# A change to a kernel

A Trainium2 kernel in raw Bass. Each change is traced through the code before it is run; then its result is given, and at the end why.

## The inputs

From the reference program:

~~~python
D_MODEL = 1024
BATCH = 1
SEQ = 256
DEPTH = 2
CHUNK = 64
Q_BLOCK = 128
NORM_EPS = 1e-6
N_MIXERS = 2
N_GDN_LAYERS = (DEPTH + 1) // 2
N_MLA_LAYERS = DEPTH // 2
GDN_K_HEADS = D_MODEL // 128
GDN_V_HEADS = 2 * GDN_K_HEADS
GDN_HEAD_K = 128
GDN_HEAD_V = 128
GDN_CONV = 4
GDN_KEY_DIM = GDN_K_HEADS * GDN_HEAD_K
GDN_VAL_DIM = GDN_V_HEADS * GDN_HEAD_V
GDN_CONV_DIM = 2 * GDN_KEY_DIM + GDN_VAL_DIM
GDN_IN_DIM = GDN_CONV_DIM + GDN_VAL_DIM + 2 * GDN_V_HEADS
MLA_HEADS = D_MODEL // 128
MLA_Q_RANK = 3 * D_MODEL // 8
MLA_KV_RANK = D_MODEL // 4
MLA_NOPE = 128
MLA_ROPE = 64
MLA_V = 128
MLA_IN_DIM = MLA_Q_RANK + MLA_KV_RANK + MLA_ROPE
ROPE_BASE = 10000.0
D_FF = -(-8 * D_MODEL // (3 * 256)) * 256
HEAD_DIM = 64
ROPE_THETA = 10000.0
BLOCK = 128
NEG_INF = -1e30
DA_HEADS = D_MODEL // (2 * HEAD_DIM)
DA_QK = DA_HEADS * 2 * HEAD_DIM
DA_V = DA_HEADS * 2 * HEAD_DIM
WINDOW = 128
SW_HEADS = D_MODEL // HEAD_DIM
SW_KV_HEADS = 4
SW_GROUP = SW_HEADS // SW_KV_HEADS
def setup_inputs(seed=0):
    out = dict(first_inputs(seed))
    for name, value in second_inputs(seed + 1).items():
        if name != "x":
            out[name + "_2"] = value
    return out
def setup_inputs(seed=0):
    import zlib
    import numpy as np
    out = dict(_drawn_inputs(seed))
    spreads = {}
    factors = {'gdn_out_norm': 2.866,
     'mla_q_norm': 8.0,
     'mla_kv_norm': 6.503,
     'ffn_norm_2': 3.323,
     'da_q_norm_2': 5.159,
     'da_k_norm_2': 5.117,
     'da_subln_2': 3.762,
     'kv_norm_2': 8.0,
     'k_norm_2': 8.0,
     'sw_q_norm_2': 8.0,
     'sw_sinks_2': 24.132}
    for name, (base, spread) in spreads.items():
        noise = np.random.default_rng([zlib.crc32(name.encode()), seed]).standard_normal(out[name].shape)
        drawn = base * np.exp(spread * noise) if base else spread * noise
        out[name] = __import__('jax').numpy.asarray(drawn.astype(out[name].dtype))
    for name, factor in factors.items():
        out[name] = (out[name] * factor).astype(out[name].dtype)
    return out
~~~

## The kernel

This version passes the check below. Parts that the changes do not touch are left out, as marked.

~~~python
from contextlib import ExitStack
import math
import concourse.bass as bass
from concourse import mybir
# ... lines 5 to 10 stand in the diff
P = 128
SEQ = 256
T = SEQ // P
D = 1024
# ... lines 15 to 17 left out
HALF = 512
# ... lines 19 to 24 left out
TAPS = 4
GH = 4
GROUPS = VH // GH
GA = GH // 2
# ... lines 29 to 31 left out
LH, NOPE, ROPE = 8, 128, 64
QR, KVR = 384, 256
LAT = QR + KVR + ROPE
HD = 64
DA_HEADS, SW_HEADS, SW_KV = 8, 16, 4
# ... lines 37 to 63 left out
class Signals:
    def __init__(self, sem):
# ... lines 66 to 77 left out
        self.dve_step = sem("dve_step")
# ... lines 79 to 108 left out
        self.sums = sem("sums")
# ... lines 110 to 113 left out
        self.ffn_act = sem("ffn_act")
        self.conv_done = sem("conv_done")
# ... lines 116 to 121 stand in the diff
        self.ba_abs = sem("ba_abs")
        self.ba_act = sem("ba_act")
# ... lines 124 to 156 left out
        self.o_psum = sem("o_psum")
# ... lines 158 to 172 left out
        self.v_ready = sem("v_ready")
        self.qr_ready = sem("qr_ready")
        self.da_copied = sem("da_copied")
# ... lines 176 to 182 left out
        self.sw_copied = sem("sw_copied")
# ... lines 184 to 186 left out
class Projection:
    def __init__(self, first, nk):
        self.first, self.nk, self.pieces = first, nk, nk
class FeedForward:
    def __init__(self, f, gu, down):
        self.f, self.gu, self.down = f, gu, down
class Transposes:
    def __init__(self, fills, banks, base, splits):
# ... lines 195 to 204 stand in the diff
        self.pT_psum = sem(f"{name}_pT_psum")
        self.pT = sem(f"{name}_pT")
        self.o_psum = sem(f"{name}_o_psum")
        self.end = sem(f"{name}_end")
class Chain:
    def __init__(self, eng, sem):
        self.eng, self.sem, self.n, self.turn = eng, sem, 0, 0
# ... lines 212 to 215 left out
    def wait(self):
        self.eng.wait_ge(self.sem, self.turn + self.n)
    def begin(self, i, per):
        self.start, self.per = self.n, per
        self.turn = i * per
    def end(self, times):
        assert self.n - self.start == self.per, (self.n - self.start, self.per)
        self.n = self.start + times * self.per
        self.turn = 0
def program(nc, a, out):
    with ExitStack() as ctx:
        def sb(name, cols, dt=F32, rows=P):
            return ctx.enter_context(nc.sbuf_tensor(name, [rows, cols], dt))
# ... lines 229 to 235 stand in the diff
        w_low = [sb(f"w_low{i}", SLOT, F32R) for i in range(SPLIT)]
        hT = sb("hT", 2 * KC * SEQ, F32R)[:, :].rearrange("p (a k n) -> p a k n", a=2, k=KC)
        with ExitStack() as under:
            arena = under.enter_context(nc.sbuf_tensor("arena", [P, 12288], F32))
        parts = sb("parts", 12288, F32R)
        work = sb("work", 11648)
        consts = sb("consts", N_CONST)
        gains = sb("gains", N_GAINS)
        convw = sb("convw", P)
# ... lines 245 to 250 stand in the diff
            return vectors[:, at:at + n]
        gfin, lam_row, alog, dtb, sinks = (vector(n) for n in ("final_norm", "da_lambda_2", "gdn_a_log", "gdn_dt_bias", "sw_sinks_2"))
        def view(region, at, *shape):
            n = 1
            for d in shape:
                n *= d
            flat = region[:, at:at + n]
            names = "abcd"[:len(shape)]
            if len(shape) == 1:
                return flat
            return flat.rearrange(f"p ({' '.join(names)}) -> p {' '.join(names)}",
                                  **{c: d for c, d in zip(names[1:], shape[1:])})
        def const(name):
            at, cols = CONST[name]
            return consts[:, at:at + cols]
        ident, ones = const("ident"), const("ones")
# ... lines 267 to 270 left out
        def cell(cols):
            at = cells[0]
            cells[0] += cols
            assert cells[0] <= 1024
            return small[:, at:at + cols]
        hn = view(arena, 8192, T, D)
        ssq, inv, rstd = cell(T), cell(T), cell(T)
        ssq_y, rs, rs_x, rs_y = cell(T), cell(T), cell(T), cell(T)
# ... lines 279 to 372 left out
        oss, oss_root = ([cell(T * GH) for _ in range(2)] for _ in range(2))
        l_cat = view(arena, 0, T, LAT)
        l_kr2 = view(arena, 1408, T, 2, ROPE)
        l_krT = view(arena, 1664, SEQ)
# ... lines 377 to 408 stand in the diff
        warm = cell(8)
        seed = cell(32)
        posf = cell(4)
        rotary = view(work, 11264, 3, 2 * T, 32)
# ... lines 413 to 442 left out
        def piece_slot(slots, n):
            k, cols, _ = pieces[n]
# ... lines 445 to 451 left out
        def quads(flat):
            return flat.rearrange("p (k n) -> p k n", k=4)
# ... lines 454 to 477 left out
        def add_transposes(fills, banks):
            base = sum(len(c.fills) for c in calls)
            split = len(fills[0][1][0][0].shape) == 3
            call = Transposes(fills, banks, base, sum(len(c.fills) for c in calls if c.splits >= 0) if split else -1)
            calls.append(call)
            return call
        def emptied(eng, g):
            eng.wait_ge(s.tp_a if g % 2 else s.tp_v, g // 2 + 1)
        def transposed(eng, call):
            end = call.base + len(call.fills) - 1
            emptied(eng, end)
            if end:
                emptied(eng, end - 1)
# ... lines 491 to 501 left out
        def empty_banks(eng, call, odd):
            for n, (_, outs) in enumerate(call.fills):
                g = call.base + n
                bank = B[call.banks[n % len(call.banks)]]
                if call.splits >= 0:
                    if odd:
                        eng.wait_ge(s.tp_psum, g + 1)
                        for dst, col, n_cols, by in outs:
                            last = nc.scalar.activation(dst[:, 0, :], bank[:, col:col + n_cols], ACT.Copy,
                                                        scale=1.0 if by is None else by)
# ... lines 512 to 523 left out
                for dst, col, n_cols, by in outs:
                    src = bank[:, col:col + n_cols]
# ... lines 526 to 530 left out
        def pair_fills(source, dst, tiles, by=None):
            fills = []
            for f in range(0, tiles, 2):
                ins = [(source(t, f + q), q * SEQ + t * P) for q in range(2) for t in range(T)]
                to = (dst[:, :, f:f + 2, :].rearrange("p a f n -> p a (f n)") if len(dst.shape) == 4
                      else dst[:, f:f + 2, :].rearrange("p f n -> p (f n)"))
                fills.append((ins, [(to, 0, HALF, by)]))
            return fills
        def norm_fills(k):
            name, row = NORM_GAINS[k]
            fills = []
            for b in range(KC // 2):
                ins = [(hn[:, t, (2 * b + q) * P:(2 * b + q + 1) * P], q * SEQ + t * P) for q in range(2) for t in range(T)]
                outs = [(hT[:, :, 2 * b + q, :], q * SEQ, SEQ, gain(name, row + 2 * b + q)) for q in range(2)]
                fills.append((ins, outs))
            return fills
# ... lines 547 to 566 stand in the diff
        def scale_outputs(tt, t):
            at = at_o[:, t, :].rearrange("p (g n) -> p g n", n=128)
            return tt(at, at, chunk_stat(0, 8)[:, t, :].unsqueeze(2).to_broadcast([P, 8, 128]), ALU.mult)
# ... lines 570 to 576 left out
        def rotate_chunk(own, tt, src, dst, pairs=halves_of, table=1):
# ... lines 578 to 588 left out
        def _(sp):
# ... lines 590 to 604 left out
        def _(pe):
            mm = nc.tensor.matmul
# ... lines 607 to 656 left out
            def turned(v):
                return lambda b, n, t: v[:, b, n, t * P:(t + 1) * P]
# ... lines 659 to 853 left out
            def ffn(F, k, after=None):
                at = F.f * GU * T
                def bank(c, t):
# ... lines 857 to 891 left out
                def hidden_in(n):
                    if n == 2:
                        turn_hidden(GU - 1)
                    if n % 2 == 0:
# ... lines 896 to 935 stand in the diff
            nc.tensor.transpose(B[1][:, 0:P], work[:, P:2 * P], ident).then_inc(s.table_psum, 1)
# ... lines 937 to 951 left out
            mm(B[4][:, T * VH:T * VH + VH], ones, gl[:, 0, :], start=True, stop=True).then_inc(s.gcum_psum, 1)
# ... lines 953 to 1022 left out
            fill_banks(pe, tp_qr)
# ... lines 1024 to 1034 stand in the diff
            ffn(ffns[1], 3, 5)
            by_tokens(a_da, HALF, lambda t: B[t], k=5)
            for c in range(1, 6):
                by_tokens(a_da + 4 * c, HALF, lambda t: B[(2 * c + t) % 8],
                          lambda t: c >= 4 and pe.wait_ge(s.da_copied, 2 * c + t - 7))
            pe.wait_ge(s.da_copied, 12)
# ... lines 1041 to 1049 stand in the diff
            transposed(pe, tp_do)
            projection(a_dout, turned(at_oT), 6)
            ffn(ffns[2], 6, 7)
            by_tokens(a_swq, HALF, lambda t: B[t], k=7)
            by_tokens(a_swq + 4, HALF, lambda t: B[2 + t])
            pe.wait_ge(s.kv_lo, 4)
            by_tokens(a_kv, HALF, lambda t: B[t], lambda t: pe.wait_ge(s.sw_copied, t + 1), src=hT2)
            pe.wait_ge(s.sw_copied, 6)
# ... lines 1058 to 1067 stand in the diff
            ffn(ffns[3], 8)
        @block.scalar
        def _(act):
            f = nc.scalar.activation
            own = Chain(act, s.act_step)
            def norm0():
                f(warm[:, 0:1], seed[:, 8:9], ACT.Sqrt)
                for t in range(T):
                    act.wait_ge(s.x_loaded, 16)
                    f(hn[:, t, :], x[:, t, :], ACT.Square, accum_out=ssq[:, t:t + 1]).then_inc(s.sq_done, 1)
# ... lines 1078 to 1081 left out
                    f(hn[:, t, 0:cols], x[:, t, 0:cols], ACT.Copy, scale=rstd[:, t:t + 1]).then_inc(s.hn_a, 1)
                empty_banks(act, tp_norm0, 1)
            def turned_high(k, t):
                for h in range(2):
                    act.wait_ge(s.xg_ready, 4 * TURN[k] + 2 * t + h + 1)
                    f(turned_tiles(hT, 0, t, h), quads(xg[:, t, h, :]), ACT.Copy).then_inc(s.h_hi, 1)
# ... lines 1088 to 1095 left out
            def projection(pr, k, done=0):
                end = pr.first + pr.pieces
# ... lines 1098 to 1107 left out
            def ffn(F, k, after=None):
                at = F.f * GU * T
                def gate(c):
                    for t in range(T):
# ... lines 1112 to 1115 left out
                        f(sg[:, c % 2, t, :], B[2 * (c % 2) + t][:, 0:256], ACT.Silu, scale=rs[:, t:t + 1]).then_inc(s.ffn_sg, 1)
                def high(c):
                    for t in range(T):
                        act.wait_ge(s.ffn_tp, at + 2 * c + t + 1)
                        f(aT[:, 0, 2 * c:2 * c + 2, t * P:(t + 1) * P], pairs(B[2 * (c % 2) + t][:, 0:256]),
                          ACT.Copy).then_inc(s.ffn_hi, 1)
                for c in range(GU + 1):
# ... lines 1123 to 1130 left out
                        high(c - 1)
                    if c < GU:
# ... lines 1133 to 1157 stand in the diff
            for n in range(SPLIT):
                split_high(act, n)
# ... lines 1160 to 1171 left out
            def tap(i):
# ... lines 1173 to 1175 left out
                f(cv[:, i % 4, :], B[6 + i % 2][:, 0:SEQ], ACT.Copy,
                  scale=cw[:, TAPS - 1, channel(i):channel(i) + 1]).then_inc(s.tap_done, 1)
# ... lines 1178 to 1193 left out
            def gate_diff(g):
                act.wait_ge(s.gb_psum, g + 1)
                for t in range(T):
                    for h in range(GH):
                        n = g * GH + h
                        last = f(g_d[:, t, h, :], B[(4 if g else 0) + t][:, h * P:(h + 1) * P], ACT.Relu, scale=-1.0,
                                 bias=gcum[:, t, n:n + 1])
# ... lines 1201 to 1369 left out
            for n in range(24):
# ... lines 1371 to 1378 left out
                used(act, a_da + n)
                banks = [B[(2 * c + t) % 8] for t in range(T)]
# ... lines 1381 to 1390 stand in the diff
            empty_banks(act, tp_do, 1)
            projection(a_dout, 6)
            ffn(ffns[2], 6, 7)
            for t in range(T):
                for h in range(2):
                    act.wait_ge(s.xkv_ready, 2 * t + h + 1)
                    f(turned_tiles(hT2, 0, t, h), quads(xg[:, t, h, :]), ACT.Copy).then_inc(s.kv_hi, 1)
            for n in range(12):
# ... lines 1399 to 1407 left out
                banks = [B[(2 * c + t) % 4] for t in range(T)]
                squared(c, lambda t: banks[t], 256 if c == 2 else HALF, 5)
                for t in range(T):
# ... lines 1411 to 1422 stand in the diff
        @block.vector
        def _(dve):
            v = nc.vector
            own = Chain(dve, s.dve_step)
            ts, tt, stt = v.tensor_scalar, v.tensor_tensor, v.scalar_tensor_tensor
            def norm0():
                for t in range(T):
# ... lines 1430 to 1432 left out
                    v.reciprocal(inv[:, t:t + 1], inv[:, t:t + 1]).then_inc(s.inv_done, 1)
                dve.wait_ge(s.rstd_done, 2)
                ts(hn[:, 1, HALF:D], x[:, 1, HALF:D], rstd[:, 1:2], None, ALU.mult).then_inc(s.hn_v, 1)
                empty_banks(dve, tp_norm0, 0)
            def residual(pr, t, done):
                if t == 0:
                    dve.wait_ge(s.sums, PROJECTIONS.index(pr.first) + 1)
# ... lines 1440 to 1495 left out
            def projection(pr, k, done=0):
                end = pr.first + pr.pieces
# ... lines 1498 to 1513 left out
            def ffn(F, k, after=None):
                at = F.f * GU * T
                def product(c):
                    for t in range(T):
                        dve.wait_ge(s.ffn_sg, at + 2 * c + t + 1)
                        g = sg[:, c % 2, t, :]
                        stt(g, B[2 * (c % 2) + t][:, 256:512], rs[:, t:t + 1], g, ALU.mult, ALU.mult).then_inc(s.ffn_prod, 1)
                def low(c):
                    for t in range(T):
                        dve.wait_ge(s.ffn_hi, at + 2 * c + t + 1)
                        hi, lo = (aT[:, b, 2 * c:2 * c + 2, t * P:(t + 1) * P] for b in range(2))
                        tt(lo, pairs(B[2 * (c % 2) + t][:, 0:256]), hi.bitcast(F32), ALU.subtract).then_inc(s.ffn_act, 1)
                for c in range(GU + 1):
# ... lines 1527 to 1532 left out
                        low(c - 1)
                    if c < GU:
# ... lines 1535 to 1573 stand in the diff
                own(ts(chunk_stat(c, n), chunk_stat(c, n), 1.0 / d, EPS, ALU.mult, ALU.add))
                own.wait()
                v.reciprocal(chunk_stat(c, n), chunk_stat(c, n)).then_inc(s.hss_inv, 1)
# ... lines 1577 to 1579 left out
            def rotate(x1, x2, o1, o2, table, t, n):
# ... lines 1581 to 1586 left out
                own(tt(o1, m[0], m[1], ALU.subtract))
                own(tt(o2, m[2], m[3], ALU.add))
                own.wait()
# ... lines 1590 to 1599 stand in the diff
            own(v.tensor_copy(gains[:, :], B[0][:, 0:N_GAINS]))
            own.wait()
            sub = gain("da_subln_2", 0)
            ts(sub, sub, 1.0 - LAMBDA_INIT, None, ALU.mult).then_inc(s.table_ready, 1)
# ... lines 1604 to 1607 left out
            def conv(i):
                n = channel(i)
                bank, c = B[6 + i % 2], cv[:, i % 4, :]
# ... lines 1611 to 1622 left out
            def scales(g):
                u = g % 2
                sums, y = kq_ssq[u], kq_root[u]
# ... lines 1626 to 1770 left out
            for g in range(GROUPS):
# ... lines 1772 to 1804 left out
                dve.wait_ge(s.o_psum, g * 2 + 1)
                rq = [per_head(q_inv[g % 2][:, t * GA:(t + 1) * GA], 2 * GD) for t in range(T)]
                tt(pairs(gd_o[g][:, 0, :]), pairs(B[2][:, :]), rq[0], ALU.mult)
                dve.wait_ge(s.o_psum, g * 2 + 2)
# ... lines 1809 to 1817 left out
            for n in range(6):
                split_low(dve, a_gout.first + n + SPLIT)
# ... lines 1820 to 1825 stand in the diff
            dve.wait_ge(s.lat_copied, 4)
            for t in range(T):
                kr = l_cat[:, t, QR + KVR:LAT].rearrange("p (n two) -> p two n", two=2)
# ... lines 1829 to 1835 left out
            v.reciprocal(lss, lss).then_inc(s.lss_inv, 1)
# ... lines 1837 to 1845 left out
            for n in range(6):
                split_low(dve, a_qup + n + SPLIT)
# ... lines 1848 to 1868 stand in the diff
                if n % 4 == 3 and c < 4:
                    dve.wait_ge(s.da_copied, 2 * c + 2)
                    lengths(c, qk_sq[:, c % 2, :, :], 8, HD)
# ... lines 1872 to 1888 stand in the diff
            own.wait()
            own(ts(chunk_stat(0, 8), chunk_stat(0, 8), 1.0 / 128, EPS, ALU.mult, ALU.add))
            own.wait()
            v.reciprocal(chunk_stat(0, 8), chunk_stat(0, 8)).then_inc(s.hss_inv, 1)
# ... lines 1893 to 1901 left out
            for t in range(T):
                for h in range(2):
                    tt(quads(xg[:, t, h, :]), quads(B[4 + 2 * t + h][:, :]), kv_gain(h), ALU.mult).then_inc(s.xkv_ready, 1)
            for t in range(T):
                for h in range(2):
# ... lines 1907 to 1912 stand in the diff
                if n % 4 == 3:
                    dve.wait_ge(s.sw_copied, 2 * c + 2)
# ... lines 1915 to 1924 left out
            dve.wait_ge(s.qk_roped, 6)
            own(rotate_chunk(own, tt, w_k, w_k2[:, :, :, 0, :]))
# ... lines 1927 to 1940 stand in the diff
        @block.gpsimd
        def _(pool):
            gp = nc.gpsimd
            own = Chain(pool, s.pool_step)
            ts, tt, copy = gp.tensor_scalar, gp.tensor_tensor, gp.tensor_copy
# ... lines 1946 to 1965 left out
            own(ts(m1, m1, -ROUND, -2 * math.pi, ALU.add, ALU.mult))
            own.wait()
            own(tt(turn_, turn_, m1, ALU.add))
# ... lines 1969 to 1986 stand in the diff
                    wide = gain_.shape[1]
                    at = groups(chunks[c], wide)
                    own(tt(at, at, gain_.unsqueeze(1).unsqueeze(1).to_broadcast([P, T, HALF // wide, wide]), ALU.mult))
                    own.wait()
                    at = groups(chunks[c])
# ... lines 1992 to 2006 stand in the diff
def constants():
# ... lines 2008 to 2011 left out
        at, cols = CONST[name]
# ... lines 2013 to 2050 left out
~~~

## The check

Each version is built for the chip and then run in the instruction-level simulator with its race detector on. The run must end, and the outputs must be finite and agree with the reference within bounds. A version can fail by a data race, a semaphore race, a deadlock, NaN or inf, wrong values, a read of memory that it has not written, or a refusal by the build. The simulator fills memory that was never written with NaN and refuses most reads of bytes that still belong to an earlier tile.

## Change 1, to the kernel above

~~~diff
--- before.py
+++ after.py
@@ -5,6 +5,7 @@
 F32 = mybir.dt.float32
 F32R = mybir.dt.float32r
 I32 = mybir.dt.int32
+BF16 = mybir.dt.bfloat16
 ALU = mybir.AluOpType
 ACT = mybir.ActivationFunctionType
 AX_X = mybir.AxisListType.X
@@ -116,6 +117,7 @@
         self.silu_done = sem("silu_done")
         self.tap_done = sem("tap_done")
         self.z_silu = sem("z_silu")
+        self.shades_ready = sem("shades_ready")
         self.mask_psum = sem("mask_psum")
         self.mask_ready = sem("mask_ready")
         self.ba_copied = sem("ba_copied")
@@ -195,10 +197,8 @@
         self.fills, self.banks, self.base = fills, banks, base
         self.splits = splits
 class Rounds:
-    def __init__(self, sem, name, rounds, scale, mask, dv, steps):
-        self.rounds, self.scale, self.mask, self.dv = rounds, scale, mask, dv
-        self.steps = steps
-        self.staged = sem(f"{name}_staged")
+    def __init__(self, sem, name, rounds, scale, masks, dv):
+        self.rounds, self.scale, self.masks, self.dv = rounds, scale, masks, dv
         self.scores = sem(f"{name}_scores")
         self.max = sem(f"{name}_max")
         self.exps = sem(f"{name}_exps")
@@ -229,7 +229,8 @@
         def sem(name):
             return ctx.enter_context(nc.semaphore(name))
         s = Signals(sem)
-        B = [ctx.enter_context(nc.psum_tensor(f"bank{i}", [P, HALF], F32)) for i in range(8)]
+        psum = ctx.enter_context(nc.psum_tensor("psum", [P, 8 * HALF], F32))
+        B = [psum[:, i * HALF:(i + 1) * HALF] for i in range(8)]
         ring = [sb(f"ring{i}", SLOT) for i in range(RING)]
         x = sb("x", T * D)[:, :].rearrange("p (t d) -> p t d", t=T)
         w_high = [sb(f"w_high{i}", SLOT, F32R) for i in range(SPLIT)]
@@ -245,6 +246,8 @@
         vectors = sb("vectors", N_VECTORS)
         small = sb("small", 1024)
         posi = sb("posi", 4, I32)
+        shades = sb("shades", 4 * P, BF16)
+        ident_b, shade_mla, shade_causal, shade_window = (shades[:, n * P:(n + 1) * P] for n in range(4))
         rope = sb("rope", 2 * 2 * T * 32)[:, :].rearrange("p (b f t n) -> p b f t n", b=2, f=2, t=T)
         def vector(name):
             at, n = VECTOR_AT[name]
@@ -377,32 +380,31 @@
         l_qr = view(arena, 1920, T, LH, ROPE)
         l_qnT = view(arena, 2944, LH, SEQ)
         l_knT = view(arena, 4992, LH, SEQ)
-        l_v = view(arena, 7040, T, LH * 128)
-        l_cqT = view(parts, 9088, 2, QR // P, SEQ)
-        l_ckvT = view(parts, 10624, 2, KVR // P, SEQ)
+        l_v = view(arena, 7040, T, LH, 129)
+        l_cqT = view(parts, 9104, 2, QR // P, SEQ)
+        l_ckvT = view(parts, 10640, 2, KVR // P, SEQ)
         l_squares = view(work, 2048, T, QR + KVR)
         l_qrT = view(work, 7936, LH // 2, SEQ)
         lss = cell(2 * T)
         at_o = view(work, 0, T, D)
         at_oT = view(parts, 0, 2, 8, SEQ)
-        at_q = view(work, 4096, 2, 2, SEQ)
-        at_qr = view(work, 5120, 2, SEQ)
-        at_k = at_qr
         at_s = view(work, 5632, 2, 2, 3 * P)
         at_pT = view(work, 7168, 2, 3 * P)
-        nmax, esum, esink, erecs = ([cell(4) for _ in range(2)] for _ in range(4))
+        at_maps = view(work, 4096, T, 2, P)
+        nmax, esum, esink, erecs = ([cell(4).rearrange("p (t j) -> p t j", t=T) for _ in range(2)] for _ in range(4))
         scratch = view(work, 6400, 4096)
         qk_sq = view(work, 6400, 2, T, HALF)
         rot = view(work, 8448, 4, T, HALF // 2)
-        d_qkv = view(arena, 0, T, 3072)
-        d_qT = view(arena, 6144, 8, SEQ)
-        d_kT = view(arena, 8192, 8, SEQ)
-        w_q = view(arena, 8192, T, D)
+        d_qk = view(arena, 0, T, 2048)
+        d_v = view(arena, 4096, T, DA_HEADS, 129)
+        d_qT = view(arena, 6160, 8, SEQ)
+        d_kT = view(arena, 8208, 8, SEQ)
         w_k = view(arena, 4096, T, SW_KV, HD)
-        w_v = view(arena, 4608, T, SW_KV * HD)
-        w_k2 = view(arena, 5120, T, SW_KV, 2, HD)
-        w_qT = view(arena, 6144, 8, SEQ)
-        w_kT = view(arena, 10240, SW_KV, SEQ)
+        w_v = view(arena, 4608, T, SW_KV, HD + 1)
+        w_k2 = view(arena, 5128, T, SW_KV, 2, HD)
+        w_qT = view(arena, 6152, 8, SEQ)
+        w_q = view(arena, 8200, T, D)
+        w_kT = view(arena, 10248, SW_KV, SEQ)
         hT2 = view(parts, 0, 2, KC, SEQ)
         hss = cell(64)
         lam = cell(4)
@@ -547,20 +549,29 @@
         tp_norm0 = add_transposes(norm_fills(0), [0, 1, 2, 3])
         tp_qr = add_transposes(pair_fills(lambda t, f: l_qr[:, t, 2 * f:2 * f + 2, :].rearrange("p h n -> p (h n)"), l_qrT, LH // 2), [6, 7])
         tp_lo = add_transposes(pair_fills(lambda t, f: at_o[:, t, f * P:(f + 1) * P], at_oT, 8), [0, 1, 2, 3])
-        tp_dq = add_transposes(pair_fills(lambda t, f: d_qkv[:, t, f * P:(f + 1) * P], d_qT, 8)
-                               + pair_fills(lambda t, f: d_qkv[:, t, D + f * P:D + (f + 1) * P], d_kT, 8), [0, 1, 2, 3])
+        tp_dq = add_transposes(pair_fills(lambda t, f: d_qk[:, t, f * P:(f + 1) * P], d_qT, 8)
+                               + pair_fills(lambda t, f: d_qk[:, t, D + f * P:D + (f + 1) * P], d_kT, 8), [0, 1, 2, 3])
         tp_do = add_transposes(pair_fills(lambda t, f: at_o[:, t, f * P:(f + 1) * P], at_oT, 8, gain("da_subln_2", 0)), [0, 1, 2, 3])
         tp_sq = add_transposes(pair_fills(lambda t, f: w_q[:, t, f * P:(f + 1) * P], w_qT, 8)
                                + pair_fills(lambda t, f: w_k2[:, t, f, :, :].rearrange("p a n -> p (a n)"), w_kT, SW_KV), [0, 1, 2, 3])
         tp_so = add_transposes(pair_fills(lambda t, f: at_o[:, t, f * P:(f + 1) * P], at_oT, 8), [0, 1, 2, 3])
-        lat_rounds = Rounds(sem, "la", LH // 2, (NOPE + ROPE) ** -0.5, const("mask_mla"), 128, 7)
-        da_rounds = Rounds(sem, "da", DA_HEADS, HD ** -0.5, const("mask_da"), 128, 10)
-        sw_rounds = Rounds(sem, "sw", SW_HEADS // 2, HD ** -0.5, const("mask_sw"), HD, 10)
+        lat_rounds = Rounds(sem, "la", LH // 2, (NOPE + ROPE) ** -0.5, (None, shade_mla), 128)
+        da_rounds = Rounds(sem, "da", DA_HEADS, HD ** -0.5, (None, shade_causal), 128)
+        sw_rounds = Rounds(sem, "sw", SW_HEADS // 2, HD ** -0.5, (shade_window, shade_causal), HD)
+        def score_banks(u):
+            return psum[:, 2 * u * HALF:(2 * u + 2) * HALF].rearrange("p (j n) -> p j n", j=2)
+        def outputs_of(A):
+            wide = A.dv + 1
+            both_t = psum[:, 6 * HALF:8 * HALF].rearrange("p (t n) -> p t n", t=T)[:, :, 0:2 * wide]
+            both_t = both_t.rearrange("p t (j n) -> p t j n", j=2)
+            return both_t[:, :, :, 0:A.dv], both_t[:, :, :, A.dv]
+        def keys_of(t):
+            return slice(t * P, t * P + (t + 1) * P)
         def ds(start, size):
             return bass.ds(start, size)
         def groups(flat, d=HD):
             return flat.rearrange("p t (g n) -> p t g n", n=d)
-        da_chunks = [d_qkv[:, :, c * HALF:(c + 1) * HALF] for c in range(4)]
+        da_chunks = [d_qk[:, :, c * HALF:(c + 1) * HALF] for c in range(4)]
         sw_chunks = [w_q[:, :, c * HALF:(c + 1) * HALF] for c in range(2)] + [w_k.rearrange("p t h n -> p t (h n)")]
         def out_sq(t):
             return qk_sq[:, t, :, :].rearrange("p t n -> p (t n)")
@@ -896,40 +907,43 @@
                         pe.wait_ge(s.ffn_act, at + n + 2)
                 projection(F.down, turned(aT), after, hidden_in)
             def attention(A, q, k, v):
-                def scores(u, i):
-                    pe.wait_ge(A.staged, i + 1)
+                def scores(i):
+                    u = i % 2
+                    for t in range(T):
+                        for n in range(len(q(i, 0, t))):
+                            for j in range(2):
+                                mm(B[2 * u + j][:, keys_of(t)], q(i, j, t)[n], k(i, j, t)[n], start=(n == 0), stop=False)
+                        for j in range(2):
+                            tiles_ = [(kt, A.masks[1 if kt == t else 0]) for kt in range(t + 1)]
+                            tiles_ = [(kt, shade) for kt, shade in tiles_ if shade is not None]
+                            for n, (kt, shade) in enumerate(tiles_):
+                                last = mm(B[2 * u + j][:, (t + kt) * P:(t + kt + 1) * P], ident_b, shade, start=False,
+                                          stop=(n == len(tiles_) - 1))
+                    last.then_inc(A.scores, 1)
+                def turned_maps(i):
                     for j in range(2):
-                        for t in range(T):
-                            terms = list(zip(q(u, j, t), k(u, j, t, i)))
-                            for n, (lhs, rhs) in enumerate(terms):
-                                last = mm(B[2 * u + j][:, t * P:t * P + (t + 1) * P], lhs, rhs, start=(n == 0), stop=(n == len(terms) - 1))
-                        last.then_inc(A.scores, 1)
-                def turned(u, i):
+                        pe.wait_ge(A.exps, i * 2 + j + 1)
+                        for n in range(3):
+                            last = nc.tensor.transpose(B[4 + j][:, n * P:(n + 1) * P], at_s[:, i % 2, j, n * P:(n + 1) * P], ident)
+                        last.then_inc(A.pT_psum, 1)
+                def values(i):
+                    wide = A.dv + 1
+                    if i:
+                        pe.wait_ge(A.end, i)
                     for j in range(2):
-                        pe.wait_ge(A.exps, i * 2 + (j + 1))
-                        for n in range(3):
-                            last = nc.tensor.transpose(B[4 + j][:, n * P:(n + 1) * P], at_s[:, u, j, n * P:(n + 1) * P], ident)
-                        last.then_inc(A.pT_psum, 1)
-                def values(u, i, g):
-                    pe.wait_ge(A.end, i + 1)
-                    for j in range(2):
-                        pe.wait_ge(A.pT, i * 2 + (j + 1))
+                        pe.wait_ge(A.pT, i * 2 + j + 1)
                         for t in range(T):
                             for kt in range(t + 1):
-                                last = mm(B[6][:, (2 * t + j) * A.dv:(2 * t + j + 1) * A.dv],
-                                          at_pT[:, j, (t + kt) * P:(t + kt + 1) * P], v(j, kt, i, g),
-                                          start=(kt == 0), stop=(kt == t))
+                                last = mm(B[6 + t][:, j * wide:(j + 1) * wide], at_pT[:, j, (t + kt) * P:(t + kt + 1) * P],
+                                          v(i, j, kt), start=(kt == 0), stop=(kt == t))
                     last.then_inc(A.o_psum, 1)
-                for u in range(2):
-                    scores(u, u)
-                with pe.Fori(0, A.rounds // 2 - 1) as g:
-                    for u in range(2):
-                        turned(u, g * 2 + u)
-                        scores(u, g * 2 + (u + 2))
-                        values(u, g * 2 + u, g)
-                for u in range(2):
-                    turned(u, A.rounds - 2 + u)
-                    values(u, A.rounds - 2 + u, A.rounds // 2 - 1)
+                scores(0)
+                scores(1)
+                for i in range(A.rounds):
+                    turned_maps(i)
+                    if i + 2 < A.rounds:
+                        scores(i + 2)
+                    values(i)
             pe.wait_ge(s.ident_loaded, 16)
             pe.wait_ge(s.rows_loaded, 16 * 2)
             nc.tensor.transpose(B[0][:, 0:N_GAINS], work[0:N_GAINS, 0:P], ident[0:N_GAINS, 0:N_GAINS]).then_inc(s.table_psum, 1)
@@ -1024,11 +1038,12 @@
             transposed(pe, tp_qr)
             pe.wait_ge(s.kn_ready, 4)
             pe.wait_ge(s.v_ready, 4)
+            pe.wait_ge(s.shades_ready, 1)
             attention(lat_rounds,
-                      lambda u, j, t: (at_q[:, u, j, t * P:(t + 1) * P], at_qr[64 * j:64 * j + 64, u, t * P:(t + 1) * P]),
-                      lambda u, j, t, i: (l_knT[:, ds(i * 2 + j, 1), 0:(t + 1) * P], l_krT[64 * j:64 * j + 64, 0:(t + 1) * P]),
-                      lambda j, kt, i, g: l_v[:, kt, ds(i * 256 + 128 * j, 128)])
-            pe.wait_ge(lat_rounds.end, LH // 2 + 1)
+                      lambda i, j, t: (l_qnT[:, 2 * i + j, t * P:(t + 1) * P], l_qrT[64 * j:64 * j + 64, i, t * P:(t + 1) * P]),
+                      lambda i, j, t: (l_knT[:, 2 * i + j, 0:(t + 1) * P], l_krT[64 * j:64 * j + 64, 0:(t + 1) * P]),
+                      lambda i, j, kt: l_v[:, kt, 2 * i + j, :])
+            pe.wait_ge(lat_rounds.end, LH // 2)
             fill_banks(pe, tp_lo)
             transposed(pe, tp_lo)
             projection(a_lout, turned(at_oT), 3)
@@ -1041,9 +1056,9 @@
             fill_banks(pe, tp_dq, lambda n: pe.wait_ge(s.qk_roped, n // 2 + 1))
             transposed(pe, tp_dq)
             attention(da_rounds,
-                      lambda u, j, t: (at_q[64 * j:64 * j + 64, u, 0, t * P:(t + 1) * P],),
-                      lambda u, j, t, i: (at_k[64 * j:64 * j + 64, u, 0:(t + 1) * P],),
-                      lambda j, kt, i, g: d_qkv[:, kt, ds(i * 128 + 2 * D, 128)])
+                      lambda i, j, t: (d_qT[64 * j:64 * j + 64, i, t * P:(t + 1) * P],),
+                      lambda i, j, t: (d_kT[64 * j:64 * j + 64, i, 0:(t + 1) * P],),
+                      lambda i, j, kt: d_v[:, kt, i, :])
             pe.wait_ge(s.da_normed, 1)
             pe.wait_ge(s.out_scaled, 1)
             fill_banks(pe, tp_do)
@@ -1058,10 +1073,10 @@
             fill_banks(pe, tp_sq, lambda n: pe.wait_ge(s.qk_roped, n // 2 + 5) if n < 4 else pe.wait_ge(s.sw_roped, 1))
             transposed(pe, tp_sq)
             attention(sw_rounds,
-                      lambda u, j, t: (at_q[64 * j:64 * j + 64, u, 0, t * P:(t + 1) * P],),
-                      lambda u, j, t, i: (at_k[64 * j:64 * j + 64, u, 0:(t + 1) * P],),
-                      lambda j, kt, i, g: w_v[:, kt, ds(g * HD, HD)])
-            pe.wait_ge(sw_rounds.end, SW_HEADS // 2 + 1)
+                      lambda i, j, t: (w_qT[64 * j:64 * j + 64, i, t * P:(t + 1) * P],),
+                      lambda i, j, t: (w_kT[64 * j:64 * j + 64, i // 2, 0:(t + 1) * P],),
+                      lambda i, j, kt: w_v[:, kt, i // 2, :])
+            pe.wait_ge(sw_rounds.end, SW_HEADS // 2)
             fill_banks(pe, tp_so)
             transposed(pe, tp_so)
             projection(a_sout, turned(at_oT), 8)
@@ -1133,25 +1148,20 @@
                         split_high(act, first + 2 + SPLIT)
                         split_high(act, first + 3 + SPLIT)
                 projection(F.down, after, 2)
-            def attention(A, sink=None):
-                def round_(u, i):
-                    act.wait_ge(A.max, i + 3)
+            def attention(A, sink=False):
+                for i in range(A.rounds):
+                    u = i % 2
+                    act.wait_ge(A.max, i + 1)
+                    if sink:
+                        f(esink[u], esink[u], ACT.Exp)
                     for j in range(2):
-                        if sink:
-                            for t in range(T):
-                                n = 2 * j + t
-                                f(esink[u][:, n:n + 1], sink(i * 2 + j), ACT.Exp, bias=nmax[u][:, n:n + 1])
                         for t in range(T):
-                            n = 2 * j + t
-                            at = at_s[:, u, j, t * P:t * P + (t + 1) * P]
-                            last = f(at, at, ACT.Exp, bias=nmax[u][:, n:n + 1], accum_out=esum[u][:, n:n + 1])
+                            last = f(at_s[:, u, j, keys_of(t)], B[2 * u + j][:, keys_of(t)], ACT.Exp, scale=A.scale,
+                                     bias=nmax[u][:, t, j:j + 1])
                         last.then_inc(A.exps, 1)
                     for j in range(2):
-                        act.wait_ge(A.pT_psum, i * 2 + (j + 1))
+                        act.wait_ge(A.pT_psum, i * 2 + j + 1)
                         f(at_pT[:, j, :], B[4 + j][:, 0:3 * P], ACT.Copy).then_inc(A.pT, 1)
-                with act.Fori(0, A.rounds // 2) as g:
-                    for u in range(2):
-                        round_(u, g * 2 + u)
             act.dma_start(consts[:, 0:P], a["consts"][:, 0:P]).then_inc(s.ident_loaded, 16)
             act.dma_start(work[0:N_GAINS, 0:P], a["gain_rows"]).then_inc(s.rows_loaded, 16)
             act.dma_start(work[:, P:2 * P], a["gdn_conv_w"].rearrange("k (t n) -> (k t) n", n=P)).then_inc(s.rows_loaded, 16)
@@ -1381,10 +1391,11 @@
                 if c < 4:
                     squared(c, lambda t: banks[t], HALF, 0)
                 for t in range(T):
-                    f(d_qkv[:, t, c * HALF:(c + 1) * HALF], banks[t][:, :], ACT.Copy, scale=rs[:, t:t + 1]).then_inc(s.da_copied, 1)
+                    dst = groups(d_qk[:, :, c * HALF:(c + 1) * HALF], P)[:, t] if c < 4 else d_v[:, t, 4 * c - 16:4 * c - 12, 0:P]
+                    f(dst, quads(banks[t][:, :]), ACT.Copy, scale=rs[:, t:t + 1]).then_inc(s.da_copied, 1)
             empty_banks(act, tp_dq, 1)
             attention(da_rounds)
-            act.wait_ge(da_rounds.end, DA_HEADS + 1)
+            act.wait_ge(da_rounds.end, DA_HEADS)
             for t in range(T):
                 f(out_sq(t), at_o[:, t, :], ACT.Square).then_inc(s.out_sq, 1)
             root(0, 8, 4)
@@ -1411,12 +1422,12 @@
                     by = rs[:, t:t + 1]
                     if c == 2:
                         f(w_k[:, t, :, :].rearrange("p h n -> p (h n)"), banks[t][:, 0:256], ACT.Copy, scale=by)
-                        f(w_v[:, t, :], banks[t][:, 256:512], ACT.Copy, scale=by).then_inc(s.sw_copied, 1)
+                        f(w_v[:, t, :, 0:HD], quads(banks[t][:, 256:512]), ACT.Copy, scale=by).then_inc(s.sw_copied, 1)
                     else:
                         f(w_q[:, t, c * HALF:(c + 1) * HALF], banks[t][:, :], ACT.Copy, scale=by).then_inc(s.sw_copied, 1)
             root(2, SW_KV, 5)
             empty_banks(act, tp_sq, 1)
-            attention(sw_rounds, lambda h: sinks[:, ds(h, 1)])
+            attention(sw_rounds, True)
             empty_banks(act, tp_so, 1)
             projection(a_sout, 8)
             ffn(ffns[3], 8)
@@ -1535,39 +1546,40 @@
                         split_low(dve, first + 2 + SPLIT)
                         split_low(dve, first + 3 + SPLIT)
                 projection(F.down, after, 2)
-            def attention(A, write, sink=None):
-                def masked(u, i):
-                    for j in range(2):
-                        dve.wait_ge(A.scores, i * 2 + (j + 1))
-                        own(stt(at_s[:, u, j, :], B[2 * u + j][:, 0:3 * P], A.scale, A.mask, ALU.mult, ALU.add))
-                        own.wait()
-                        for t in range(T):
-                            n = 2 * j + t
-                            own(v.reduce_max(nmax[u][:, n:n + 1], at_s[:, u, j, t * P:t * P + (t + 1) * P], AX_X))
-                        if sink:
-                            own.wait()
-                            own(ts(nmax[u][:, 2 * j:2 * j + 2], nmax[u][:, 2 * j:2 * j + 2], sink(i * 2 + j), None, ALU.max))
+            def attention(A, write, sink=False):
+                outs, sums = outputs_of(A)
+                def maxima(i):
+                    u = i % 2
+                    dve.wait_ge(A.scores, i + 1)
+                    for t in range(T):
+                        own(v.reduce_max(nmax[u][:, t, :], score_banks(u)[:, :, keys_of(t)], AX_X))
+                    own.wait()
+                    if not sink:
+                        ts(nmax[u], nmax[u], -A.scale, None, ALU.mult).then_inc(A.max, 1)
+                        return
+                    each = sinks[:, 2 * i:2 * i + 2].unsqueeze(1).to_broadcast([P, T, 2])
+                    own(stt(nmax[u], nmax[u], A.scale, each, ALU.mult, ALU.max))
+                    own.wait()
+                    own(tt(esink[u], each, nmax[u], ALU.subtract))
                     own.wait()
                     ts(nmax[u], nmax[u], -1.0, None, ALU.mult).then_inc(A.max, 1)
-                def finished(u, i):
-                    dve.wait_ge(A.exps, i * 2 + 2)
+                def finished(i):
+                    u = i % 2
+                    dve.wait_ge(A.o_psum, i + 1)
                     if sink:
-                        own(tt(esum[u], esum[u], esink[u], ALU.add))
+                        own(tt(esum[u], sums, esink[u], ALU.add))
                         own.wait()
-                    own(v.reciprocal(erecs[u], esum[u]))
+                    own(v.reciprocal(erecs[u], esum[u] if sink else sums))
                     own.wait()
-                    dve.wait_ge(A.o_psum, i + 1)
-                    write(erecs[u], i)
-                for u in range(2):
-                    masked(u, u)
-                with dve.Fori(0, A.rounds // 2 - 1) as g:
-                    own.begin(g, 2 * A.steps)
-                    for u in range(2):
-                        finished(u, g * 2 + u)
-                        masked(u, g * 2 + (u + 2))
-                own.end(A.rounds // 2 - 1)
-                for u in range(2):
-                    finished(u, A.rounds - 2 + u)
+                    write(i, outs, erecs[u]).then_inc(A.end, 1)
+                maxima(0)
+                maxima(1)
+                for i in range(A.rounds):
+                    if i + 2 < A.rounds:
+                        maxima(i + 2)
+                    finished(i)
+            def per_map(e, dv):
+                return e.unsqueeze(3).to_broadcast([P, T, 2, dv])
             def lengths(c, sq, n, d):
                 own(v.reduce_sum(chunk_stat(c, n), groups(sq, d), AX_X))
                 own.wait()
@@ -1590,10 +1602,6 @@
             own(v.memset(seed, 0.0))
             own.wait()
             v.memset(seed[:, 16:17], 0.0).then_inc(s.seeded, 1)
-            for n, A in enumerate((lat_rounds, da_rounds, sw_rounds)):
-                for u in range(2):
-                    v.memset(seed[:, 2 + 2 * n + u:3 + 2 * n + u], 0.0).then_inc(A.max, 1)
-                v.memset(seed[:, 27 + n:28 + n], 0.0).then_inc(A.end, 1)
             for n in range(SPLIT):
                 split_low(dve, n)
             dve.wait_ge(s.table_psum, 1)
@@ -1820,6 +1828,7 @@
             outputs_low(GROUPS - 1, 0)
             projection(a_gout, 1, 6)
             ffn(ffns[0], 1, 2)
+            v.memset(l_v[:, :, :, P:P + 1], 1.0)
             for n in range(6):
                 split_low(dve, a_lat + n + SPLIT)
             dve.wait_ge(s.rope_ready, 1)
@@ -1848,21 +1857,17 @@
             for c in range(2):
                 used(dve, a_kvup + 2 * c + 1)
                 for t in range(T):
-                    v.tensor_copy(l_v[:, t, c * HALF:(c + 1) * HALF], B[2 + 2 * t + c][:, :]).then_inc(s.v_ready, 1)
+                    v.tensor_copy(l_v[:, t, 4 * c:4 * c + 4, 0:P], quads(B[2 + 2 * t + c][:, :])).then_inc(s.v_ready, 1)
                 for n in range(2):
                     split_low(dve, a_kvup + 2 * c + n + SPLIT)
             empty_banks(dve, tp_qr, 0)
-            def lat_write(erec, i):
-                for j in range(2):
-                    for t in range(T):
-                        n = 2 * j + t
-                        last = ts(at_o[:, t, ds(i * 256 + j * 128, 128)], B[6][:, (2 * t + j) * 128:(2 * t + j + 1) * 128],
-                                  erec[:, n:n + 1], None, ALU.mult)
-                last.then_inc(lat_rounds.end, 1)
+            def lat_write(i, outs, e):
+                return tt(at_o[:, :, 2 * i * P:2 * (i + 1) * P].rearrange("p t (j n) -> p t j n", j=2), outs, per_map(e, P), ALU.mult)
             attention(lat_rounds, lat_write)
             empty_banks(dve, tp_lo, 0)
             projection(a_lout, 3)
             ffn(ffns[1], 3, 5)
+            v.memset(d_v[:, :, :, P:P + 1], 1.0)
             for n in range(24):
                 split_low(dve, a_da + n + SPLIT)
                 c = n // 4
@@ -1872,17 +1877,14 @@
                 elif n % 4 == 1 and 1 <= c <= 4:
                     scaled(c - 1, da_chunks[c - 1], 8, 0).then_inc(s.qk_scaled, 1)
             empty_banks(dve, tp_dq, 0)
-            def da_write(erec, i):
-                own(ts(erec[:, 2:4], erec[:, 2:4], lam[:, 3:4], None, ALU.mult))
-                for t in range(T):
-                    own(ts(at_o[:, t, ds(i * 128, 128)], B[6][:, (2 * t) * 128:(2 * t + 1) * 128], erec[:, t:t + 1], None, ALU.mult))
-                own.wait()
-                for t in range(T):
-                    last = stt(at_o[:, t, ds(i * 128, 128)], B[6][:, (2 * t + 1) * 128:(2 * t + 2) * 128], erec[:, 2 + t:3 + t],
-                               at_o[:, t, ds(i * 128, 128)], ALU.mult, ALU.add)
-                last.then_inc(da_rounds.end, 1)
+            def da_write(i, outs, e):
+                own(ts(e[:, :, 1], e[:, :, 1], lam[:, 3:4], None, ALU.mult))
+                own.wait()
+                own(tt(at_maps, outs, per_map(e, P), ALU.mult))
+                own.wait()
+                return tt(at_o[:, :, i * P:(i + 1) * P], at_maps[:, :, 0, :], at_maps[:, :, 1, :], ALU.add)
             attention(da_rounds, da_write)
-            dve.wait_ge(da_rounds.end, DA_HEADS + 1)
+            dve.wait_ge(da_rounds.end, DA_HEADS)
             for t in range(T):
                 dve.wait_ge(s.out_sq, t + 1)
                 own(v.reduce_sum(chunk_stat(0, 8)[:, t, :], out_sq(t).rearrange("p (g n) -> p g n", n=128), AX_X))
@@ -1907,6 +1909,7 @@
                     dve.wait_ge(s.kv_hi, 2 * t + h + 1)
                     tt(turned_tiles(hT2, 1, t, h), quads(xg[:, t, h, :]), turned_tiles(hT2, 0, t, h).bitcast(F32),
                        ALU.subtract).then_inc(s.kv_lo, 1)
+            v.memset(w_v[:, :, :, HD:HD + 1], 1.0)
             for n in range(12):
                 split_low(dve, a_swq + n + SPLIT)
                 c = n // 4
@@ -1927,14 +1930,9 @@
             own.wait()
             v.tensor_copy(w_k2[:, :, :, 1, :], w_k2[:, :, :, 0, :]).then_inc(s.sw_roped, 1)
             empty_banks(dve, tp_sq, 0)
-            def sw_write(erec, i):
-                for j in range(2):
-                    for t in range(T):
-                        n = 2 * j + t
-                        last = ts(at_o[:, t, ds(i * 128 + j * HD, HD)], B[6][:, (2 * t + j) * HD:(2 * t + j + 1) * HD],
-                                  erec[:, n:n + 1], None, ALU.mult)
-                last.then_inc(sw_rounds.end, 1)
-            attention(sw_rounds, sw_write, lambda h: sinks[:, ds(h, 1)])
+            def sw_write(i, outs, e):
+                return tt(at_o[:, :, i * P:(i + 1) * P].rearrange("p t (j n) -> p t j n", j=2), outs, per_map(e, HD), ALU.mult)
+            attention(sw_rounds, sw_write, True)
             empty_banks(dve, tp_so, 0)
             projection(a_sout, 8)
             ffn(ffns[3], 8)
@@ -1969,18 +1967,12 @@
             own.wait()
             own(ts(turn_, turn_, PI_IN, -PI_IN, ALU.min, ALU.max))
             ts(ang, ang, PI_IN, -PI_IN, ALU.min, ALU.max).then_inc(s.angles, 1)
-            def stage(A, copies):
-                with pool.Fori(0, A.rounds // 2) as g:
-                    for u in range(2):
-                        i = g * 2 + u
-                        pool.wait_ge(A.max, i + 1)
-                        for dst, src in copies(u, i, g):
-                            last = copy(dst, src)
-                        last.then_inc(A.staged, 1)
+            copy(ident_b, ident)
+            copy(shade_mla, const("mask_mla")[:, 0:P])
+            copy(shade_causal, const("mask_da")[:, 0:P])
+            copy(shade_window, const("mask_sw")[:, P:2 * P]).then_inc(s.shades_ready, 1)
             pool.wait_ge(s.qup_copied, 4)
             rotate_chunk(own, tt, l_qraw, l_qr, evens_odds, 0).then_inc(s.qr_ready, 1)
-            transposed(pool, tp_qr)
-            stage(lat_rounds, lambda u, i, g: [(at_q[:, u, :, :], l_qnT[:, ds(i * 2, 2), :]), (at_qr[:, u, :], l_qrT[:, ds(i, 1), :].rearrange("p a n -> p (a n)"))])
             def roped(chunks, gains_, before):
                 for c, gain_ in enumerate(gains_):
                     pool.wait_ge(s.qk_scaled, before + c + 1)
@@ -1992,15 +1984,9 @@
                     rotate_chunk(own, tt, at, at).then_inc(s.qk_roped, 1)
                     pool.wait_ge(s.qk_roped, before + c + 1)
             roped(da_chunks, [vector("da_q_norm_2")] * 2 + [vector("da_k_norm_2")] * 2, 0)
-            transposed(pool, tp_dq)
-            stage(da_rounds, lambda u, i, g: [(at_q[:, u, 0, :], d_qT[:, ds(i, 1), :].rearrange("p a n -> p (a n)")),
-                                           (at_k[:, u, :], d_kT[:, ds(i, 1), :].rearrange("p a n -> p (a n)"))])
             pool.wait_ge(s.hss_ready, 5)
             scale_outputs(tt, 1).then_inc(s.out_scaled, 1)
             roped(sw_chunks, [vector("sw_q_norm_2")] * 2, 4)
-            transposed(pool, tp_sq)
-            stage(sw_rounds, lambda u, i, g: [(at_q[:, u, 0, :], w_qT[:, ds(i, 1), :].rearrange("p a n -> p (a n)")),
-                                           (at_k[:, u, :], w_kT[:, ds(g, 1), :].rearrange("p a n -> p (a n)"))])
 _LAYERS = ["gdn_w_in", "gdn_conv_w", "gdn_w_out", "mla_w_in", "mla_w_q_up", "mla_w_kv_up", "mla_w_out", "da_w_qkv_2",
            "da_w_o_2", "sw_w_q_2", "sw_w_o_2"]
 _PLAIN = ["x", "ffn_w_gate_up", "ffn_w_down", "w_gate_up_2", "w_down_2", "w_kv_2"]
~~~

### Trace

1. Inventory, in diff order.
   - BF16 and semaphore `shades_ready` are added. `Rounds` loses `staged` and `steps` and gains a `masks` pair.
   - PSUM becomes one tensor, with `B[i]` as 512-column slices of it. The `shades` bf16 tile holds 4x128 columns.
   - Views: `l_v`, `d_v` and `w_v` gain a ones column, and `l_cqT`, `l_ckvT`, `d_qT`, `d_kT`, `w_k2`, `w_qT`, `w_q`, `w_kT` shift. `at_q` and `at_k` go, and `at_maps` is new. `nmax`, `esum`, `esink`, `erecs` are each two buffers of [P,2,2].
   - Helpers `score_banks`, `outputs_of` and `keys_of` are new.
   - PE attention is unrolled. The mask is added by a matmul, and outputs use banks 6 and 7.
   - ACT attention reads scores straight from PSUM. DVE attention is split into `maxima` and `finished`.
   - The seeding of `A.max` and `A.end` is gone, and final waits lose their +1. Memsets of ones columns are added, writers are rewritten, and pool staging is replaced by four shade copies.

2. Layout. `l_v` is 7040 + 2*8*129 = 9104, where `l_cqT` now starts. Adding 1536 gives 10640 and adding 1024 gives 11664, below 12288. `d_v` is 4096 + 2064 = 6160, `d_qT` ends at 8208 and `d_kT` at 10256. `w_v` is 4608 + 520 = 5128, `w_k2` ends at 6152, `w_qT` at 8200, `w_q` at 10248 and `w_kT` at 11272. `at_maps` takes work 4096 to 4608, clear of `at_o` (0 to 2048) and `at_s` (from 5632). The seams are exact. The shades add 1024 bytes per partition; the full total cannot be formed from the printed lines.

3. Score groups. Does a start clear a partial sum still needed? For t=0 the products go to columns 0:128 of banks 2u and 2u+1, then the shade matmul closes with `stop`. Only then does t=1 start on 128:384. The PSUM page says `first_mm` clears bits over the whole bank, not data, and t=0 is already complete. At t=1, tiles kt=0 and kt=1 land at columns 128:256 and 256:384, as `(t + kt) * P` says. For `(None, shade)` only kt=1 is added. No partial sum is lost. The mask values stand in left-out `constants()`.

4. Operands. `reduce_max` takes [P,2,128] or [P,2,256] from PSUM and gives [P,2]. `tt(esum[u], sums, esink[u], ...)` has one PSUM input, and each writer's `tt` on `outs` has one PSUM input (`outs`) and one SBUF input. The PSUM page's limit of one PSUM tensor input for VectorE is kept. In `lat` and `da` the output matmuls write 129 columns at 0 and 129 of bank 6+t, 258 in all, within 512; in `sw` they write fewer. Pool copies only SBUF to SBUF. These forms are legal.

5. Shade sources. `copy(ident_b, ident)` reads what ACT's DMA writes under `ident_loaded`. The pool waits before it are in left-out lines 1946 to 1965, so neither safety nor a race can be shown here. The PE side waits `shades_ready` 1.

6. PE against ACT and DVE, round 0. `scores(0)` and `scores(1)` bring `A.scores` to 2. DVE `maxima(0)` waits 1 and `maxima(1)` waits 2, making `A.max` 2. ACT round 0 waits `A.max` 1, writes `at_s[0]`, and brings exps to 2. PE `turned_maps(0)` waits exps 1 and 2, then issues `scores(2)` into banks 0 and 1. Those banks' readers are finished: ACT by exps 2, DVE by `A.max` 1 before it. `values(0)` waits pT 1 and 2 and gives o_psum 1. `values(1)` waits `A.end` 1, given by `finished(0)`. In the last `sw` round, i=7, `values(7)` waits end 7, and the final wait is 8 = `SW_HEADS // 2`. No cycle appears: `finished(i)` needs o_psum i+1, which needs `A.end` i from an earlier `finished`.

7. DVE now runs `maxima(i + 2)` before `finished(i)`. Which parity buffers does that touch too early? `nmax[u]` is written by `maxima(2)` after `wait_ge(A.scores, 3)`. `scores(2)` followed exps 2, so ACT's bias reads of round 0 are over. `erecs[u]` and `esum[u]` are written only in `finished`. In `lat` and `da` (`sink` false), `maxima` returns after `nmax`, so those two are ordered. `da_write` waits between its scale, product and sum.

8. With `sink` true there is one more buffer. `maxima(i)` does `own(tt(esink[u], each, nmax[u], ALU.subtract))`; ACT does `f(esink[u], esink[u], ACT.Exp)` after `wait_ge(A.max, i + 1)`; `finished(i)` reads `tt(esum[u], sums, esink[u], ALU.add)`. By hand in `sw`:
   - `maxima(0)` writes `esink[0]`, and ACT round 0 exponentiates it in place.
   - DVE i=0: `maxima(2)` waits scores 3, then overwrites `esink[0]` with sink 4 and 5 minus their maxima, and increments `A.max` to 3.
   - DVE `finished(0)` then waits o_psum 1 and reads `esink[0]`, meant as round 0's value.
   
   Round 0's value is already gone, on every schedule.

9. Is that read at least ordered against ACT? ACT round 2 starts on `A.max` 3, after its own round 1, and writes `esink[0]` by Exp. DVE's `finished(0)` read comes after `A.max` 3 and o_psum 1. ACT round 2 waits for neither `A.end` nor any later DVE semaphore before that write. ACT's round 1 `pT_psum` wait reaches `turned_maps(1)`, which PE issues after `values(0)`; that shows o_psum 1, not the DVE read. `values(1)`, which does wait `A.end` 1, comes after `turned_maps(1)`, so it holds nothing on ACT's path. Nothing orders the write with the read, and the same happens for i = 1 to 5. Rounds 6 and 7 have no later `maxima`.

10. Remaining places. `at_pT` of round 1 is written after `turned_maps(1)`, behind `values(0)` in PE order, and the TensorE page says matmuls complete in program order. Bank 4+j is rewritten only after `values` waited pT. `at_s[u]` of round 2 follows ACT's `pT_psum` waits of round 0. `d_v[:, t, 4 * c - 16:4 * c - 12, 0:P]` gives heads 0:4 and 4:8 for c = 4 and 5, and the ones columns are untouched by copies of width P or HD. Whether left-out users of the arena touch the new ones columns cannot be seen.

11. Weighing. The certain fault is `esink[u]`: ACT's in-place Exp for round i+2 and DVE's read for round i touch the same SBUF bytes with no order. The stale sink would also give wrong denominators, but a run with the race detector on meets the conflict inside the sliding-window attention, before any output comparison. An unordered shade copy would, if real, carry the same letter. The forecast is a data race on `esink`.

Verdict before the run: it fails with a data race (chance of passing: 4 in 100).

### Result

The version failed with a data race.

~~~text
RaceCondition: Single-core race (core 0)
WRITE(small) without proper synchronization with prior op READ(small) which is DVE instruction #1311, but this WRITE is only synchronized with DVE instructions through #1310.
Prior Instruction I-14467 : DVE TensorTensor wait:S[sw_o_psum]>=1 out=[dt.float32@small_set+706:[[1024, 128], [1, 4]]] in=[dt.float32@psum_set+3136:[[4096, 128], [512, 2], [65, 2]], dt.float32@small_set+714:[[1024, 128], [1, 4]]] op=AluOpType.add  update:S[dve_step]++1
Current Instruction I-11605 : ACT Activation wait:S[sw_max]>=3 out=[dt.float32@small_set+714:[[1024, 128], [1, 4]]] in=[dt.float32@small_set+714:[[1024, 128], [1, 4]], 0, 1, 0] func=ActivationFunctionType.Exp 
~~~

## Trying a fix

Steps 8 and 9 found this: DVE #1311, `finished(0)`, reads `small+714`, that is `esink[0]`, while ACT's Exp after `sw_max` 3 writes it. A round's sink must outlive `maxima(i + 2)`, so three buffers are needed; swapping the calls would undo the overlap.

~~~diff
--- before.py
+++ after.py
@@ -392,5 +392,6 @@
         at_pT = view(work, 7168, 2, 3 * P)
         at_maps = view(work, 4096, T, 2, P)
-        nmax, esum, esink, erecs = ([cell(4).rearrange("p (t j) -> p t j", t=T) for _ in range(2)] for _ in range(4))
+        nmax, esum, erecs = ([cell(4).rearrange("p (t j) -> p t j", t=T) for _ in range(2)] for _ in range(3))
+        esink = [cell(4).rearrange("p (t j) -> p t j", t=T) for _ in range(3)]
         scratch = view(work, 6400, 4096)
         qk_sq = view(work, 6400, 2, T, HALF)
@@ -1154,5 +1155,5 @@
                     act.wait_ge(A.max, i + 1)
                     if sink:
-                        f(esink[u], esink[u], ACT.Exp)
+                        f(esink[i % 3], esink[i % 3], ACT.Exp)
                     for j in range(2):
                         for t in range(T):
@@ -1561,5 +1562,5 @@
                     own(stt(nmax[u], nmax[u], A.scale, each, ALU.mult, ALU.max))
                     own.wait()
-                    own(tt(esink[u], each, nmax[u], ALU.subtract))
+                    own(tt(esink[i % 3], each, nmax[u], ALU.subtract))
                     own.wait()
                     ts(nmax[u], nmax[u], -1.0, None, ALU.mult).then_inc(A.max, 1)
@@ -1568,5 +1569,5 @@
                     dve.wait_ge(A.o_psum, i + 1)
                     if sink:
-                        own(tt(esum[u], sums, esink[u], ALU.add))
+                        own(tt(esum[u], sums, esink[i % 3], ALU.add))
                         own.wait()
                     own(v.reciprocal(erecs[u], esum[u] if sink else sums))
~~~

Rounds i and i+2 now use different buffers. The next writer of a buffer, `maxima(i + 3)`, follows `finished(i)` and its `own.wait()`, and ACT's round i+3 waits for that `maxima`. Four more columns of `small` are taken; the message puts these cells near 714 of 1024, so room is likely. Both earlier attentions ran clean. A later slip in the sliding-window rounds or wrong values remain the small risk. Chance of passing: 91 in 100.

The patched version passed the check.

The run confirms that three buffers end the reported race, and that the build's `assert cells[0] <= 1024` holds with four more columns; the patched version was not run on a chip. It cures the fault: round i's sink term survives until `finished(i)`. It adds no wait and keeps `maxima(i + 2)` ahead of `finished(i)`, giving up only those columns. The printed code shows no other place to mend.

## Why change 1 failed

The rule is one of depth. Moving `maxima(i + 2)` ahead of `finished(i)` lets the increment that releases ACT's round i+2 come before DVE's last read of round i, so a buffer indexed `i % 2` is one too few.

Before the change, DVE ran `finished` and then `masked` of round i+2, and ACT's `act.wait_ge(A.max, i + 3)`, with two seeded increments, put its round 2 write after `finished(0)`. A chip would be harmed: the code's own DVE order destroys round 0's term, so the denominator is wrong whatever ACT does (not run).

The trace in hindsight. The forecast was right. Steps 8 and 9 decided it, and both hold: step 8 gave the lost value and step 9 the missing order. The range i = 1 to 5 recounts correctly, since `i + 2 < A.rounds` with 8 rounds holds for i = 0 to 5, and step 9 had already treated i = 0.

Step 5, on the shade copies, and the end of step 10, on the ones columns, rested on left-out lines. The patched version keeps both, so its pass closes them for the simulator only. The lost value of step 8, a second harm, is absent from the patched version.

To carry over. When a loop is reordered so that the producer of round i+2 runs before the consumer of round i, recount the depth of every buffer passed between them. Include those that another engine rewrites in place, and check which wait puts that rewrite after the old read.
